# A change to a kernel

A Trainium2 kernel in raw Bass. Each change is traced through the code before it is run; then its result is given, and at the end why.

## The inputs

From the reference program:

~~~python
D_MODEL = 1024
BATCH = 1
SEQ = 1024
DEPTH = 1
DEC_BATCH = 8
DEC_SEQ = 1
PAST_LEN = 8192
PAGE_SIZE = 128
D_MIX = 2 * D_MODEL
D_SSD = D_MIX // 2
SSD_HEAD_DIM = 64
SSD_HEADS = D_SSD // SSD_HEAD_DIM
SSD_STATE = 128
SSD_GROUPS = 2
CONV_K = 4
SSD_CONV_DIM = D_SSD + 2 * SSD_GROUPS * SSD_STATE
D_MLSTM = D_MIX - D_SSD
MLSTM_HEADS = 4
MLSTM_DK = D_MLSTM // MLSTM_HEADS
MLSTM_DV = D_MLSTM // MLSTM_HEADS
CHUNK = 128
PEER_HEADS = 8
PEER_NKEYS = 128
PEER_EXPERTS = PEER_NKEYS * PEER_NKEYS
PEER_DKEY = 256
PEER_TOPK = 16
PEER_BLOCK = 256
ALPHA = (2.0 * DEPTH) ** 0.25
BETA = (8.0 * DEPTH) ** -0.25
LN_EPS = 1e-5
IN_SPLITS = (D_SSD, SSD_CONV_DIM, SSD_HEADS, D_MLSTM, D_MLSTM, D_MLSTM, MLSTM_HEADS, MLSTM_HEADS)
IN_COLS = sum(IN_SPLITS)
kernel_name = 'hybrid_ssd_mlstm_peer_step'
~~~

The reference program's inputs, by name, type and shape:

~~~text
x_prompt: float32 [1, 1024, 1024]
x_sample: float32 [8, 1, 1024]
state_ssd: float32 [1, 8, 16, 64, 128]
state_ssd_conv: float32 [1, 8, 3, 1536]
state_mlstm_c: float32 [1, 8, 4, 256, 256]
state_mlstm_n: float32 [1, 8, 4, 256]
state_mlstm_m: float32 [1, 8, 4]
state_mlstm_conv: float32 [1, 8, 3, 1024]
w_in: float32 [1, 1024, 5656]
conv_ssd_w: float32 [1, 4, 1536]
conv_ssd_b: float32 [1, 1536]
dt_bias: float32 [1, 16]
a_log: float32 [1, 16]
d_skip: float32 [1, 16]
ssd_norm_g: float32 [1, 1024]
conv_m_w: float32 [1, 4, 1024]
conv_m_b: float32 [1, 1024]
w_mq: float32 [1, 4, 256, 256]
w_mk: float32 [1, 4, 256, 256]
b_igate: float32 [1, 4]
b_fgate: float32 [1, 4]
mlstm_norm_g: float32 [1, 4, 256]
w_out: float32 [1, 2048, 1024]
ln1_g: float32 [1, 1024]
ln1_b: float32 [1, 1024]
peer_wq: float32 [1, 1024, 2048]
peer_keys: float32 [1, 8, 2, 128, 128]
peer_u: float32 [1, 16384, 1024]
peer_v: float32 [1, 16384, 1024]
ln2_g: float32 [1, 1024]
ln2_b: float32 [1, 1024]
~~~

## The kernel

This version passes the check below. Parts that the changes do not touch are left out, as marked.

~~~python
import concourse.bass as bass
from concourse import mybir
from concourse.alu_op_type import AluOpType as ALU
from contextlib import ExitStack
import numpy as np
P = 128
D = 1024
KD = D // P
SEQ = 1024
CH = 128
NCH = SEQ // CH
NSMP = 8
NTOK = SEQ + NSMP
NPAD = SEQ + CH
NH, HD, NST, NG = 16, 64, 128, 2
MH, DK = 4, 256
KT = DK // P
NCT = 20
BT0, CT0, UT0 = 8, 10, 12
PH, NK, TOPK = 8, 128, 16
NE = NK * NK
NHC = 2 * PH
# ... lines 23 to 25 left out
TN = NTOK // 3
ALPHA = 2.0 ** 0.25
# ... lines 28 to 33 stand in the diff
    def __init__(self, eng, sem, base=0, plain=None):
        self.eng, self.sem, self.base, self.plain, self.n = eng, sem, base, plain, 0
    def link(self, ins):
        ins.then_inc(self.sem, 1)
        self.n += 1
        self.eng.wait_ge(self.sem, self.base + self.n)
# ... lines 40 to 42 left out
def steps(eng, n, first=0):
# ... lines 44 to 53 left out
def free(eng, sem, value):
    if not isinstance(value, int) or value > 0:
        eng.wait_ge(sem, value)
def build(nc, a, o):
    f32, f32r = mybir.dt.float32, mybir.dt.float32r
    ACT = mybir.ActivationFunctionType
    def dram(name, shape, dt=f32):
        return nc.dram_tensor(name, shape, dt).ap()
    cht_d = dram("cht_d", (NCH, P, NCT, CH))
    chs_d = dram("chs_d", (P, NCT, NSMP))
    tok_d = dram("tok_d", (6, NTOK, 512))
    rows_d = dram("rows_d", (NCH, NROW, CH))
    rows_s_d = dram("rows_s_d", (NROW, NSMP))
    wp_d = dram("wp_d", (NHC, P, KD, NK))
    mixt_d = dram("mixt_d", (NPAD // CH, P, 16, CH))
    bc_d = dram("bc_d", (NSMP, 4, P))
    ych_d = dram("ych_d", (P, 8, NSMP))
    top = ExitStack()
    with top:
# ... lines 73 to 80 left out
        PB = top.enter_context(nc.psum_tensor("PB", [P, 8, 512], f32))
        ident = top.enter_context(nc.sbuf_tensor("ident", [P, P], f32))
        def two(b):
            return PB[:, b:b + 2, :].rearrange("p a n -> p (a n)")
        s_pre = nc.alloc_semaphore(name="scan_preloaded")
        with ExitStack() as ctx:
            def sb(name, shape, dt=f32):
                return ctx.enter_context(nc.sbuf_tensor(name, shape, dt))
            with ExitStack() as early:
                def sbe(name, shape):
                    return early.enter_context(nc.sbuf_tensor(name, shape, f32))
# ... lines 92 to 101 left out
            with ExitStack() as tok:
                def sbt(name, shape, dt=f32):
                    return tok.enter_context(nc.sbuf_tensor(name, shape, dt))
# ... lines 105 to 464 left out
                    def split(parts, src, half, done, n):
                        pool.sem_inc(s_go, 1)
                        nc.gpsimd.tensor_copy(parts[0][:, :, :], src).then_inc(half, 1)
                        pool.wait_ge(half, n)
                        nc.gpsimd.tensor_tensor(parts[1][:, :, :], src, parts[0][:, :, :].bitcast(f32), ALU.subtract).then_inc(done, 1)
# ... lines 470 to 582 left out
        end_phase()
# ... lines 584 to 598 stand in the diff
    B = NSMP
    def sb(name, shape, dt=f32):
        return ctx.enter_context(nc.sbuf_tensor(name, shape, dt))
    def sb2(name, shape):
        return [sb(f"{name}{q}", shape) for q in range(2)]
    wmq, wmk, rb, cht, rows_all = pre
    rows = rows_all[0:NROW, :]
# ... lines 606 to 612 stand in the diff
    def heads(ap, n):
        return ap.rearrange("p (h n) -> p h n", n=n)
    def wide(ap, n):
        return ap.unsqueeze(2).to_broadcast([ap.shape[0], ap.shape[1], n])
    gs, gm, dsk = sb("gs", [P, D]), sb("gm", [P, D]), sb("dsk", [P, NH])
    maskp, onec = sb("maskp", [P, CH]), sb("onec", [P, 1])
    zo = sb("zo", [P, 4, 512])
# ... lines 620 to 625 left out
    xtok, xdt, xdec, dx = (sb(n, [P, D]) for n in ("xtok", "xdt", "xdec", "dx"))
    kw = sb("kw", [P, D])
    hT, cst, nst = sb("hT", [P, D]), sb("cst", [P, MH * KT, DK + 1]), sb("nst", [P, MH * KT])
    ysb, yst, sq, og = (sb(n, [P, D]) for n in ("ysb", "yst", "sq", "og"))
    nx, num = sb("nx", [P, MH, DK + 1]), sb("num", [P, MH, DK + 1])
# ... lines 631 to 638 stand in the diff
    cs, vb = [cs0, sb("cs1", [P, MH * KT, DK])], [vb0, sb("vb1", [P, D])]
# ... lines 640 to 657 stand in the diff
    DVE_LINKS = 9
    def gate_y(ch, r, z, y):
        ch.link(V.tensor_tensor(y, y, z, ALU.mult))
        V.tensor_tensor_reduce(out=sq[0:r, :], in0=y, in1=y, scale=1.0 / D, scalar=EPS,
                               op0=ALU.mult, op1=ALU.add, accum_out=rs[0:r, 0:1])
# ... lines 663 to 667 left out
    def head_out(dve, ch, r, em, n, y, num, qn, den, og, meanwhile=None):
# ... lines 669 to 689 left out
        V.tensor_tensor(heads(mix[0:r, D:2 * D], DK), num[:, :, 0:DK], heads(og, DK), ALU.mult).then_inc(s["dve_mix"], 1)
    def root(act, r, n):
        act.wait_ge(s["dve_var"], n + 1)
        S.activation(rs[0:r, :], rs[0:r, :], ACT.Ln).then_inc(s["act_ln"], 1)
        act.wait_ge(s["act_ln"], n + 1)
        S.activation(rs[0:r, :], rs[0:r, :], ACT.Exp, scale=-0.5).then_inc(s["act_rs"], 1)
    def mix_transposes(pe, r, n):
        pe.wait_ge(s["dve_mix"], n + 1)
        for j in range(16):
            last = T.transpose(PB[:, 4 + j // 4, (j % 4) * CH:(j % 4) * CH + r], mix[0:r, j * P:(j + 1) * P], ident[0:r, 0:r])
        last.then_inc(s["pe_tr"], 1)
# ... lines 701 to 719 stand in the diff
        @block.sync
        def _(sp):
            for i, q in pairs():
# ... lines 723 to 734 left out
                else:
                    sp.dma_start(rb[:, :, :].rearrange("p r t -> p (r t)"), rows_d[i, 0:R_DT, :].rearrange("r t -> (r t)").partition_broadcast(P)).then_inc(s["rb"], 16)
# ... lines 737 to 743 stand in the diff
                    sp.dma_start(dsk[:, :], a["d_skip"].partition_broadcast(P)).then_inc(s["w"], 16)
# ... lines 745 to 747 left out
                if i == 0:
                    sp.dma_start(chs[:, :, :], chs_d[:, UT0:NCT, :]).then_inc(ss["ld"], 16)
# ... lines 750 to 757 stand in the diff
                sp.dma_start(vb[q][:, :].rearrange("p (j n) -> p j n", j=2),
                             tok_d[2:4, bass.ds(i + SEQ, 1), :].rearrange("j b n -> (j b) n").partition_broadcast(P)).then_inc(s_in[q], 16)
                free(sp, s["dve_mix"], i)
                sp.sem_inc(s["passed"], 1)
# ... lines 762 to 768 left out
            sp.wait_ge(ss["outer"], NCH - 1)
# ... lines 770 to 795 stand in the diff
                            last = T.matmul(PB[32 * h:32 * h + B, bank, 0:DK], chs[:, h * KT + k, :], w[:, h, k, :],
                                            start=k == 0, stop=k == KT - 1, tile_position=(0, 32 * h))
                last.then_inc(ss["qk"], 1)
            def sample_turn():
                pe.wait_ge(ss["qkr"], 1)
                for w in range(2):
# ... lines 802 to 813 stand in the diff
                free(pe, s["dve_c1"], i)
                pe.wait_ge(s["rows"], 16 * (i + 1))
                pe.sem_inc(s["passed"], 1)
# ... lines 817 to 838 left out
                pe.sem_inc(s["passed"], 1)
# ... lines 840 to 854 left out
                for h in range(NH):
                    last = T.matmul(two(0)[:, h * HD:(h + 1) * HD], L[:, h, :], xdt[:, h * HD:(h + 1) * HD], start=True, stop=True)
# ... lines 857 to 862 stand in the diff
                pe.wait_ge(s["dve_att"], i + 1)
                if i:
# ... lines 865 to 870 stand in the diff
                last.then_inc(s["pe_hn"], 1)
                pe.wait_ge(s["dve_y"], i + 1)
# ... lines 873 to 878 stand in the diff
# ... lines 879 to 889 left out
                pe.wait_ge(s["dve_num"], i + 1)
# ... lines 891 to 929 stand in the diff
                for h in range(MH):
                    last = S.copy(qkr[32 * h:32 * h + B, :, :], PB[32 * h:32 * h + B, 6:8, 0:DK])
                last.then_inc(ss["qkr"], 1)
                act.wait_ge(ss["qkt"], 1)
                def turned(w):
# ... lines 935 to 947 stand in the diff
# ... lines 948 to 982 left out
                else:
# ... lines 984 to 991 stand in the diff
# ... lines 992 to 997 left out
                    for k in range(KT):
# ... lines 999 to 1028 stand in the diff
            pool.wait_ge(s["mask"], 1)
# ... lines 1030 to 1032 left out
            for i, q in pairs():
# ... lines 1034 to 1042 left out
                G.tensor_tensor(heads(dx[:, :], HD), heads(xtok[:, :], HD), wide(dsk[:, :], HD), ALU.mult).then_inc(s["pool_dx"], 1)
                pool.wait_ge(s["act_small"], i + 1)
                free(pool, s["pe_hn"], i)
                G.tensor_tensor(heads(xdec[:, :], HD), heads(xdt[:, :], HD), wide(e_de[q][:, :], HD), ALU.mult).then_inc(s["pool_xdec"], 1)
                pool.wait_ge(s["zo"], 32 * (i + 1))
                free(pool, s["dve_mix"], i)
# ... lines 1049 to 1070 stand in the diff
                V.tensor_tensor(pr[:, :, :], ns[:, :, :], qs, ALU.mult).then_inc(ss["cur"], 1)
                dve.wait_ge(ss["cur"], 1)
# ... lines 1073 to 1078 stand in the diff
                dve.wait_ge(s["act_xt"], i + 1)
                free(dve, s["pe_y"], i)
                free(dve, s["pool_xdec"], i)
                V.tensor_tensor(heads(xdt[:, :], HD), heads(xtok[:, :], HD), wide(cols[q][:, R_DT:R_DT + NH], HD), ALU.mult).then_inc(s["dve_xdt"], 1)
# ... lines 1083 to 1092 left out
                V.tensor_tensor(L[:, NH:NH + MH, :], L[:, NH:NH + MH, :], heads(PB[:, 2, :], CH), ALU.mult).then_inc(s["dve_att"], 1)
                if i == 0:
# ... lines 1095 to 1103 stand in the diff
                dve.wait_ge(s["pe_hn"], i + 1)
                V.tensor_tensor(hT[:, :], hT[:, :], two(6), ALU.add).then_inc(s["dve_h"], 1)
# ... lines 1106 to 1110 left out
                dve.wait_ge(s["act_nx"], i + 1)
# ... lines 1112 to 1117 stand in the diff
                    last.then_inc(s["dve_" + done], 1)
                dve.wait_ge(s["dve_num"], i + 1)
# ... lines 1120 to 1138 stand in the diff
    ORDER = (0, 1, 5, 6, 2, 7, 3, 4, 8)
# ... lines 1140 to 1151 left out
    def dram(name, shape, dt=f32):
        return nc.dram_tensor(name, shape, dt).ap()
# ... lines 1154 to 1186 left out
    with ExitStack() as ctx:
        def sb(name, shape, dt=f32):
            return ctx.enter_context(nc.sbuf_tensor(name, shape, dt))
        with ExitStack() as first:
            first.enter_context(nc.sbuf_tensor("wo_hold", [P, 16, D], f32))
            wp = first.enter_context(nc.sbuf_tensor("wp", [P, NHC, KD, NK], f32))
        with ExitStack() as second:
            def sb2(name, shape):
                return second.enter_context(nc.sbuf_tensor(name, shape, f32))
# ... lines 1196 to 1215 left out
        wd, hg = sb("wd", [P, 2, TD]), sb("hg", [P, 2, TD])
# ... lines 1217 to 1226 stand in the diff
        pos = sb("pos", [P, PH, TOPK], u32)
# ... lines 1228 to 1234 stand in the diff
        res = sb("res", [P, 4, PH, TOPK])
        topv = res[:, 0, :, :]
        res_ix = res[:, 3, :, :].rearrange("p h k -> p (h k)").bitcast(u32)
        exf = sb("exf", [P, PH, TOPK])
# ... lines 1239 to 1244 stand in the diff
        dg, fold = sb("dg", [P, 2, 2, 64]), sb("fold", [P, 64])
        x1g_a, acc_a = sb("x1g", [P, D]), sb("acc", [P, D])
# ... lines 1247 to 1265 left out
        s_mt = [sem(f"mixt{n}") for n in range(2)]
# ... lines 1267 to 1281 left out
        with nc.Block() as block:
# ... lines 1283 to 1290 stand in the diff
                    if p == 1:
                        sp.wait_ge(s["x1c"], 1)
                    free(sp, s["x1t"], p)
                    free(sp, s["x1st"], 16 * (p - 1))
                    sp.dma_start(x1[:, :], a["x_tok"][tok(ORDER[p]), :]).then_inc(s["xr"], 16)
                def wide(dst, name, done):
                    sp.dma_start(dst, a[name].partition_broadcast(P)).then_inc(done, 16)
# ... lines 1298 to 1351 left out
                def load_xs(n):
# ... lines 1353 to 1368 stand in the diff
                    q, at = background(t)
# ... lines 1370 to 1478 left out
                    pool.sem_inc(s["passed"], 1)
# ... lines 1480 to 1491 left out
                    pool.sem_inc(s["passed"], 1)
# ... lines 1493 to 1508 left out
                        pool.sem_inc(s["passed"], 1)
# ... lines 1510 to 1512 left out
                    pool.sem_inc(s["passed"], 1)
                    gather(vbf[:, b, :], "peer_v", ixs[:, b:b + 1], s_vs[b])
            @block.vector
            def _(dve):
                ch = Chain(dve, c_p, 0, s["passed"])
                def norm1(p, step):
                    if step == 0:
                        dve.wait_ge(s["mixg"], 4 * p + 1)
                        dve.wait_ge(s["xr"], 16 * (p + 1))
                        V.scalar_tensor_tensor(x1[:, :], x1[:, :], ALPHA, two(2), ALU.mult, ALU.add).then_inc(s["stt"], 1)
                        dve.wait_ge(s["stt"], p + 1)
                    elif step == 1:
                        V.bn_stats(st6[:, 0, :], x1[:, 0:512])
                        ch.link_plain(V.bn_stats(st6[:, 1, :], x1[:, 512:D]))
                    elif step == 2:
                        ch.link(V.bn_aggr(mv[:, :], st6[:, :, :]))
                        V.tensor_scalar(mv[:, 1:2], mv[:, 1:2], EPS, None, ALU.add).then_inc(s["var"], 1)
                    elif step == 3:
                        dve.wait_ge(s["sq"], p + 1)
                        ch.link(V.reciprocal(mv[:, 1:2], mv[:, 1:2]))
                    elif step == 4:
                        dve.wait_ge(s["gl1"], 16)
                        V.scalar_tensor_tensor(x1[:, :], x1[:, :], mv[:, 0:1], gb1[:, :], ALU.subtract, ALU.mult).then_inc(s["mulg"], 1)
                        dve.wait_ge(s["mulg"], p + 1)
                    else:
                        dve.wait_ge(s["gl2"], 16)
                        V.scalar_tensor_tensor(x1[:, :], x1[:, :], mv[:, 1:2], gb2[:, :], ALU.mult, ALU.add).then_inc(s["x1"], 1)
# ... lines 1540 to 1545 left out
                    dve.sem_inc(s["passed"], 1)
# ... lines 1547 to 1638 left out
                        V.tensor_scalar(mv7[:, 1:2], mv7[:, 1:2], EPS, None, ALU.add).then_inc(s["yvar"], 1)
# ... lines 1640 to 1652 left out
                        V.scalar_tensor_tensor(acc[r], x1g[r], ALPHA, two(0), ALU.mult, ALU.add).then_inc(s["ysum"], 1)
                    else:
                        V.tensor_tensor(acc[r], acc[r], two(0), ALU.add).then_inc(s["ysum"], 1)
# ... lines 1656 to 1673 left out
                def u_low(b, x):
# ... lines 1675 to 1680 stand in the diff
                V.memset(ones4[:, :], TOPK - 1)
                V.tensor_tensor(fold[:, :], ident[:, 0:64], ident[:, 64:128], ALU.add)
# ... lines 1683 to 1693 stand in the diff
# ... lines 1694 to 1805 left out
            def _(act):
# ... lines 1807 to 1972 left out
                act.wait_ge(s["stored"], 16 * (NCH + 2))
# ... lines 1974 to 1980 stand in the diff
                        free(pe, s["stt"], p)
                    for h in range(2):
                        last = T.matmul(PB[:, 2 + h, :], mt[:, m % 2, j % 4, :], wo[:, j, h * 512:(h + 1) * 512], start=j == 0, stop=j == 15)
                    if j % 4 == 3:
                        last.then_inc(s["mixg"], 1)
                def transposes(p):
                    pe.wait_ge(s["x1"], p + 1)
                    free(pe, s["scc"], 4 * p)
                    pe.sem_inc(s["passed"], 1)
                    for j in range(KD):
                        last = T.transpose(PB[:, 6 + j // 4, (j % 4) * CH:(j % 4 + 1) * CH], x1[:, j * P:(j + 1) * P], ident[:, :])
# ... lines 1992 to 2002 stand in the diff
# ... lines 2003 to 2008 left out
                    pe.sem_inc(s["passed"], 1)
# ... lines 2010 to 2024 left out
                def block_v(b):
# ... lines 2026 to 2030 left out
                    for d in range(ND):
                        for n in range(2):
                            last = T.matmul(PB[:, 2 * d + n, :], wd[:, b % 2, d * CH:(d + 1) * CH], vbd[b % 8][:, n * 512:(n + 1) * 512],
# ... lines 2034 to 2046 stand in the diff
                for t in range(SD):
# ... lines 2048 to 2089 left out
                        pe.sem_inc(s["passed"], 1)
# ... lines 2091 to 2107 left out
                        pe.sem_inc(s["passed"], 1)
# ... lines 2109 to 2179 left out
    outs = {"y": (NTOK, D), "conv_p": (NCT, P, 3), "conv_s": (NCT, P, 3, NSMP), "p_ssd": (P, D),
            "p_c": (P, MH * KT, DK), "p_n": (P, MH * KT), "p_m": (MH, 1), "s_ssd": (NSMP, NH * HD, NST),
            "s_c": (NSMP, MH * DK, DK), "s_n": (P, MH * KT, NSMP), "s_m": (MH, NSMP)}
# ... lines 2183 to 2188 left out
    for name, shape in outs.items():
# ... lines 2190 to 2205 left out
~~~

## The check

Each version is built for the chip and then run in the instruction-level simulator with its race detector on. The run must end, and the outputs must be finite and agree with the reference within bounds. A version can fail by a data race, a semaphore race, a deadlock, NaN or inf, wrong values, a read of memory that it has not written, or a refusal by the build. The simulator fills memory that was never written with NaN and refuses most reads of bytes that still belong to an earlier tile.

## Change 1, to the kernel above

~~~diff
--- before.py
+++ after.py
@@ -28,6 +28,8 @@
 EPS = 1e-5
 BIG = 1e30
 NEG = -3e38
+MT_AT = 156288
+MIX_GAP = (MT_AT - 98944) // 4
 R_NACS, R_M, R_WLOG, R_DT, R_G, R_MT, NROW = 0, 16, 20, 24, 40, 44, 48
 NB = 4
 class Chain:
@@ -584,15 +586,18 @@
         s_wo = [nc.alloc_semaphore(name=f"w_out{n}") for n in range(4)]
         with ExitStack() as late:
             wo = late.enter_context(nc.sbuf_tensor("wo", [P, 16, D], f32))
-            mt0 = late.enter_context(nc.sbuf_tensor("mt0", [P, 12, CH], f32))
+            wp0 = late.enter_context(nc.sbuf_tensor("wp_first", [P, 4, KD, NK], f32))
+            late.enter_context(nc.sbuf_tensor("late_gap", [P, MIX_GAP], f32))
+            first = [late.enter_context(nc.sbuf_tensor(n, shape, f32))
+                     for n, shape in (("mt", [P, 2, 4, CH]), ("x1", [P, D]), ("x1T", [P, KD, CH]), ("gb1", [P, D]), ("gb2", [P, D]))]
         with ExitStack() as ctx:
-            build_scan(nc, a, o, ctx, sem, PB, ident, two, wo, s_wo, s_pre, pre, mt0, cht_d, chs_d, ych_d, tok_d, rows_d, rows_s_d, mixt_d)
+            build_scan(nc, a, o, ctx, sem, PB, ident, two, wo, s_wo, s_pre, pre, wp0, first, wp_d, cht_d, chs_d, ych_d, tok_d, rows_d, rows_s_d, mixt_d)
         end_phase()
         build_peer(nc, a, o, locals())
 def pairs():
     for i in range(NCH):
         yield i, i % 2
-def build_scan(nc, a, o, ctx, sem, PB, ident, two, wo, s_wo, s_pre, pre, mt0, cht_d, chs_d, ych_d, tok_d, rows_d, rows_s_d, mixt_d):
+def build_scan(nc, a, o, ctx, sem, PB, ident, two, wo, s_wo, s_pre, pre, wp0, first, wp_d, cht_d, chs_d, ych_d, tok_d, rows_d, rows_s_d, mixt_d):
     f32 = mybir.dt.float32
     ACT = mybir.ActivationFunctionType
     V, S, G, T = nc.vector, nc.scalar, nc.gpsimd, nc.tensor
@@ -606,7 +611,10 @@
     sb("wmq_hold", [P, MH, KT, DK]), sb("wmk_hold", [P, MH, KT, DK])
     sb("rb_hold", [P, R_DT, CH])
     vb0, cs0 = sb("vb0", [P, D]), sb("cs0", [P, MH * KT, DK])
-    sb("rows_hold", [P, CH]), sb("states_gap", [P, 8 * NST + 3 * P])
+    sb("rows_hold", [P, CH])
+    rsb, qkr, chs = sb("rsb", [P, NROW, B]), sb("qkr", [P, 2, DK]), sb("chs", [P, NCT - UT0, B])
+    onesq, gch = sb("onesq", [P, P]), sb("gch", [P, 8])
+    sb("states_gap", [P, 8 * NST + 3 * P - NROW * B - 2 * DK - (NCT - UT0) * B - P - 8])
     sb("cht_hold", [P, NCT, CH])
     qT, kT = sb("qT", [P, MH * KT, CH]), sb("kT", [P, MH * KT, CH])
     L = sb("L", [P, NH + MH, CH])
@@ -631,8 +639,6 @@
     den = sb("den", [P, 8])
     stt, mv, rs = sb("stt", [P, MH, 6]), sb("mv", [P, MH, 2]), sb("rs", [P, 5])
     mix, mixT = sb("mix", [P, 2 * D]), sb("mixT", [P, 16, CH])
-    chs = sb("chs", [P, NCT - UT0, B])
-    rsb = sb("rsb", [P, NROW, B])
     scl = sb("scl", [P, 20, B])
     wos, ks, qs = (scl[:, lo:hi, :] for lo, hi in ((0, 4), (4, 12), (12, 20)))
     wss = sb("wss", [P, MH, B])
@@ -640,18 +646,22 @@
     t4 = sb("t4s", [P, MH * KT, DK])
     ns, pr = sb("ns", [P, 8, B]), sb("pr", [P, 8, B])
     ych = sb("ych", [P, 8, B])
-    nrow = sb("nrow", [P, DK])
-    qkr = sb("qkr", [P, 2, DK])
-    e_ems, den_s = sb("e_ems", [B, MH]), sb("den_s", [B, 8])
-    z_s, o_s, y_s, num_s = dx[0:B, :], xdt[0:B, :], xtok[0:B, :], yst[0:B, :]
-    num_d = nc.dram_tensor("num_d", (B, D), f32).ap()
+    qsm = sb("qsm", [P, B * (B * MH * KT + 1)])
+    numr, orow, grow = sb("numr", [P, DK]), sb("orow", [P, DK]), sb("grow", [P, DK])
+    emr, denr, rsr = sb("emr", [P, 1]), sb("denr", [P, 2]), sb("rsr", [P, 1])
+    sttr, mvr = sb("sttr", [P, 6]), sb("mvr", [P, 2])
+    ysq, rsy = sb("ysq", [P, 8, B]), sb("rsy", [P, B])
+    mixs = sb("mixs", [P, 16, B])
+    mt0 = sb("mt0", [P, 16, CH])
+    z_s = t4[0:B, 0:4, :]
+    mte, x1e, _, g1e, b1e = first
     s = {n: sem("scan_" + n) for n in (
         "w wqk setup mask rows ch rb v zo pe_a pe_b pe_bk act_k pe_kk pe_st pe_tr pe_y pe_ys pe_hn pe_ni pe_nx pe_c1 pe_c2 "
         "act_xt act_small act_l act_qk act_l2 act_mt act_nx pool_l pool_arg pool_xdec pool_dx pool_hs pool_og "
         "dve_xdt dve_kw dve_mm dve_att dve_y dve_ys dve_h dve_num dve_var act_ln act_rs dve_c1 dve_c2 dve_mix "
-        "outs stored passed pad mt0").split()}
+        "outs stored passed mt0 x0 mt1 wp0 mix0").split()}
     ss = {n: sem("smp_" + n) for n in (
-        "ld zo qk qkr qkt qkc exp arg nst cur outer c_new num numc num_out num_in den end").split()}
+        "ld zeroed pad z_turned y2 ysum yvar yln yrs qk qkr qkt qkc exp arg nst cur outer c_new num numc den den_kept var ln rs mix turned kept stored").split()}
     s_in = [sem(f"smp_states_loaded{q}") for q in range(2)]
     s_out = [sem(f"smp_states_stored{q}") for q in range(2)]
     c_d, c_p = sem("dve_chain_scan"), sem("dve_chain_smp")
@@ -701,19 +711,16 @@
     def mix_store(act, r, n):
         act.wait_ge(s["pe_tr"], n + 1)
         free(act, s["stored"], 16 * n)
-        if r < CH:
-            act.wait_ge(s["pad"], 1)
         for j in range(4):
             last = S.copy(mixT[:, 4 * j:4 * j + 4, 0:r], PB[:, 4 + j, :].rearrange("p (a n) -> p a n", n=CH)[:, :, 0:r])
         last.then_inc(s["act_mt"], 1)
         act.wait_ge(s["act_mt"], n + 1)
         act.dma_start(mixt_d[n], mixT[:, :, :]).then_inc(s["stored"], 16)
-    def sample_stores(eng, n):
-        eng.wait_ge(ss["numc"], n + 1)
-        for h in range(MH):
-            eng.dma_start(num_d[n:n + 1, h * DK:(h + 1) * DK], nrow[32 * h + n:32 * h + n + 1, :]).then_inc(ss["num_out"], 16)
+    def sample_store(eng, n):
         eng.wait_ge(ss["c_new"], n + 1)
         eng.dma_start(o["s_c"][bass.ds(n, 1)].rearrange("b (j p) v -> p (b j) v", p=P), cs[n % 2][:, :, :]).then_inc(s_out[n % 2], 16)
+    def quarter(ap, h):
+        return ap[32 * h:32 * h + B]
     def by_head(ap):
         return ap.rearrange("p (h k) b -> p h k b", k=KT)
     with nc.Block() as block:
@@ -737,7 +744,14 @@
                     free(sp, s["pe_ys"], i)
                     sp.dma_start(cht[:, :, :], cht_d[i]).then_inc(s["ch"], 16)
                 if i >= 2:
-                    sample_stores(sp, i - 2)
+                    sample_store(sp, i - 2)
+                if i == 2:
+                    for h in range(MH):
+                        sp.dma_start(quarter(orow, h), tok_d[4 + h // 2, SEQ:NTOK, h % 2 * DK:h % 2 * DK + DK]).then_inc(ss["ld"], 16)
+                        sp.dma_start(quarter(grow, h), a["mlstm_g"][h * DK:(h + 1) * DK].partition_broadcast(B)).then_inc(ss["ld"], 16)
+                if i == 3:
+                    sp.wait_ge(s["stored"], 16)
+                    sp.dma_start(mt0[:, :, :], mixt_d[0]).then_inc(s["mt0"], 16)
                 if i == 0:
                     sp.dma_start(gs[:, :], a["ssd_g"].partition_broadcast(P)).then_inc(s["w"], 16)
                     sp.dma_start(gm[:, :], a["mlstm_g"].partition_broadcast(P)).then_inc(s["w"], 16)
@@ -750,8 +764,12 @@
                     sp.dma_start(rsb[:, :, :], rows_s_d.partition_broadcast(P)).then_inc(ss["ld"], 16)
                     sp.dma_start(ns[:, :, :], a["n_state"]).then_inc(ss["ld"], 16)
                     sp.dma_start(ych[:, :, :], ych_d).then_inc(ss["ld"], 16)
-                    sp.dma_start(e_ems[:, :], rows_s_d[R_MT:R_MT + MH, :].rearrange("h b -> b h"),
-                                  allow_slow_non_contiguous=True).then_inc(ss["ld"], 16)
+                    sp.dma_start(z_s.rearrange("b (j x) n -> b j (x n)", j=2), tok_d[0:2, SEQ:NTOK, :].rearrange("j t n -> t j n")).then_inc(ss["ld"], 16)
+                    sp.dma_start(gch[:, :], a["ssd_g"].rearrange("(j p) -> p j", p=P), allow_slow_non_contiguous=True).then_inc(ss["ld"], 16)
+                    sp.wait_ge(ss["zeroed"], 1)
+                    sp.dma_start(mixt_d[NCH].rearrange("p j t -> p (j t)"), cst[:, :, :].rearrange("p j n -> p (j n)")[:, 0:16 * CH]).then_inc(ss["pad"], 16)
+                    for h in range(MH):
+                        sp.dma_start(quarter(emr, h), rows_s_d[R_MT + h, :].unsqueeze(1), allow_slow_non_contiguous=True).then_inc(ss["ld"], 16)
                 free(sp, s_out[q], 16 * (i // 2))
                 free(sp, ss["outer"], i - 1)
                 sp.dma_start(cs[q][:, :, :], a["c_state"][bass.ds(i, 1)].rearrange("b (j p) v -> p (b j) v", p=P)).then_inc(s_in[q], 16)
@@ -770,26 +788,32 @@
             late_w_out(1)
             sp.wait_ge(s["pe_b"], NCH)
             late_w_out(0)
+            sample_store(sp, NCH - 2)
             sp.wait_ge(s["dve_y"], NCH)
-            sp.wait_ge(s["pe_y"], NCH)
-            sp.wait_ge(s["pool_xdec"], NCH)
-            for dst, j in ((z_s, 0), (o_s, 4)):
-                sp.dma_start(dst.rearrange("p (j n) -> p j n", j=2),
-                             tok_d[j:j + 2, SEQ:NTOK, :].rearrange("j t n -> t j n")).then_inc(ss["zo"], 16)
             sp.wait_ge(s["pe_ys"], NCH)
+            sp.wait_ge(ss["num"], NCH - 1)
             sp.wait_ge(s_out[0], 16 * NCH // 2)
             late_w_out(2)
             sp.wait_ge(s["pe_nx"], NCH)
             late_w_out(3)
-            sp.wait_ge(s["pe_ni"], NCH)
-            sp.wait_ge(s["stored"], 16)
-            sp.dma_start(mt0[:, :, :], mixt_d[0, :, 0:12, :]).then_inc(s["mt0"], 16)
-            sp.wait_ge(s["mt0"], 16)
-            sp.wait_ge(s_wo[3], 16)
+            sp.wait_ge(s["dve_mix"], NCH)
+            sp.dma_start(x1e[:, :], a["x_tok"][0:CH, :]).then_inc(s["x0"], 16)
+            sp.dma_start(g1e[:, :], a["ln1_g"].partition_broadcast(P)).then_inc(s["x0"], 16)
+            sp.dma_start(mte[:, 0, :, :], mixt_d[1, :, 0:4, :]).then_inc(s["mt1"], 16)
+            for j in range(4):
+                sp.dma_start(wp0[:, j, :, :], wp_d[j]).then_inc(s["wp0"], 16)
+            sp.wait_ge(s["pe_tr"], NCH)
+            sp.dma_start(b1e[:, :], a["ln1_b"].partition_broadcast(P)).then_inc(s["x0"], 16)
+            sp.wait_ge(s["x0"], 48)
+            sp.wait_ge(s["mt1"], 16)
+            sp.wait_ge(s["wp0"], 64)
         @block.tensor
         def _(pe):
             def sample_start():
-                pe.wait_ge(ss["ld"], 16 * 5)
+                pe.wait_ge(ss["ld"], 16 * 10)
+                for j in range(8):
+                    last = T.transpose(PB[:, 4, j * B:(j + 1) * B], z_s.rearrange("b j n -> b (j n)")[:, j * P:(j + 1) * P], ident[0:B, 0:B])
+                last.then_inc(ss["z_turned"], 1)
                 for k in range(KT):
                     for w, bank in ((wmq, 6), (wmk, 7)):
                         for h in range(MH):
@@ -802,12 +826,13 @@
                     for e in range(KT):
                         last = T.transpose(PB[:, 2, (w * KT + e) * P:(w * KT + e + 1) * P], qkr[:, w, e * P:(e + 1) * P], ident[:, :])
                 last.then_inc(ss["qkt"], 1)
-            def sample_num(n):
+            def sample_num(n, bank=2):
                 pe.wait_ge(ss["c_new"], n + 1)
                 for e in range(2):
                     for k in range(KT):
                         for h in range(MH):
-                            last = T.matmul(PB[32 * h:32 * h + B, 2, e * P:(e + 1) * P], qs[:, h * KT + k, :],
+                            j = (n * MH * KT + h * KT + k) * B
+                            last = T.matmul(PB[32 * h:32 * h + B, bank, e * P:(e + 1) * P], qsm[:, j:j + B],
                                             cs[n % 2][:, h * KT + k, e * P:(e + 1) * P], start=k == 0, stop=k == KT - 1, tile_position=(0, 32 * h))
                 last.then_inc(ss["num"], 1)
             for i, q in pairs():
@@ -857,6 +882,8 @@
                 last.then_inc(s["pe_y"], 1)
                 free(pe, s["act_mt"], i)
                 free(pe, s["dve_h"], i)
+                if i == 0:
+                    pe.wait_ge(ss["y2"], 1)
                 for g in range(NG):
                     last = T.matmul(PB[:, 4 + g, :], cht[:, CT0 + g, :], hT[:, g * 512:(g + 1) * 512], start=True, stop=True)
                 last.then_inc(s["pe_ys"], 1)
@@ -865,6 +892,7 @@
                     sample_num(i - 1)
                 else:
                     sample_turn()
+                    T.matmul(PB[:, 3, 320:384], onesq[:, :], ysq[:, :, :].rearrange("p a b -> p (a b)"), start=True, stop=True).then_inc(ss["ysum"], 1)
                 pe.wait_ge(s["pool_xdec"], i + 1)
                 for g in range(NG):
                     last = T.matmul(PB[:, 6 + g, :], btok[:, g * NST:(g + 1) * NST], xdec[:, g * 512:(g + 1) * 512], start=True, stop=True)
@@ -873,6 +901,7 @@
                 free(pe, ss["numc"], i)
                 if i == 0:
                     pe.wait_ge(ss["qkc"], 1)
+                    pe.wait_ge(ss["yvar"], 1)
                 for h in range(MH):
                     for k in range(KT):
                         last = T.matmul(PB[:, h, 0:DK + 1], qT[:, h * KT + k, :], cst[:, h * KT + k, :], start=k == 0, stop=k == KT - 1)
@@ -891,39 +920,36 @@
                 for j in range(4, 8):
                     last = T.matmul(PB[:, j, 0:DK + 1], kw[:, j * P:(j + 1) * P], v1[:, j // KT, :], start=True, stop=True)
                 last.then_inc(s["pe_c2"], 1)
+            def first_mix(lo, hi):
+                for j in range(lo, hi):
+                    if j % 4 == 0:
+                        pe.wait_ge(s_wo[j // 4], 16)
+                    for h in range(2):
+                        last = T.matmul(PB[:, 2 + h, :], mt0[:, j, :], wo[:, j, h * 512:(h + 1) * 512], start=j == 0, stop=j == 15)
+                return last
             pe.wait_ge(s["dve_c1"], NCH)
-            sample_num(NCH - 1)
-            pe.wait_ge(s["dve_c2"], NCH)
+            pe.wait_ge(s["mt0"], 16)
             for h in range(MH):
                 for k in range(KT):
-                    T.matmul(PB[0:B, 0, h:h + 1], pr[:, h * KT + k, :], onec[:, :], start=k == 0, stop=k == KT - 1)
-            for j in range(8):
-                last = T.transpose(two(4)[0:B, j * P:(j + 1) * P], ych[:, j, :], ident[:, :])
+                    last = T.matmul(PB[32 * h:32 * h + B, 1, 0:1], pr[:, h * KT + k, :], onec[:, :], start=k == 0, stop=k == KT - 1, tile_position=(0, 32 * h))
             last.then_inc(ss["den"], 1)
-            def first_mix(j):
-                if j % 4 == 0:
-                    pe.wait_ge(s_wo[j // 4], 16)
-                for h in range(2):
-                    T.matmul(PB[:, 2 + h, :], mt0[:, j, :], wo[:, j, h * 512:(h + 1) * 512], start=j == 0, stop=False)
-            pe.wait_ge(s["mt0"], 16)
-            pe.wait_ge(ss["numc"], NCH)
-            for j in range(3):
-                first_mix(j)
-            pe.wait_ge(ss["end"], 1)
+            first_mix(0, 4)
+            sample_num(NCH - 1, 0)
+            first_mix(4, 6)
             mix_transposes(pe, P, NCH - 1)
-            for j in range(3, 9):
-                first_mix(j)
-            pe.wait_ge(s["act_mt"], NCH)
-            mix_transposes(pe, B, NCH)
-            for j in range(9, 12):
-                first_mix(j)
+            pe.wait_ge(ss["mix"], 1)
+            for e in range(KT):
+                last = T.transpose(PB[:, 1, (e + 1) * P:(e + 2) * P], numr[:, e * P:(e + 1) * P], ident[:, :])
+            last.then_inc(ss["turned"], 1)
+            first_mix(6, 16).then_inc(s["mix0"], 1)
+            pe.wait_ge(s["mix0"], 1)
         @block.scalar
         def _(act):
             S.preload_act_table_set("natural_log_exp_and_others")
             def sample_start():
-                act.wait_ge(ss["ld"], 16 * 5)
+                act.wait_ge(ss["ld"], 16 * 10)
                 S.activation(wos, rsb[:, R_WLOG:R_WLOG + MH, :], ACT.Exp)
-                S.activation(e_ems[:, :], e_ems[:, :], ACT.Exp, scale=-1.0)
+                S.activation(emr[:, :], emr[:, :], ACT.Exp, scale=-1.0)
                 act.wait_ge(ss["arg"], 1)
                 S.activation(wss[:, :, :], wss[:, :, :], ACT.Exp).then_inc(ss["exp"], 1)
                 act.wait_ge(ss["qk"], 1)
@@ -935,13 +961,6 @@
                     return PB[:, 2, w * DK:(w + 1) * DK].rearrange("p (k h x) -> p h k x", k=KT, h=MH)[:, :, :, 0:B]
                 S.copy(by_head(qs), turned(0))
                 S.activation(by_head(ks), turned(1), ACT.Copy, scale=DK ** -0.5).then_inc(ss["qkc"], 1)
-            def sample_out(n):
-                act.wait_ge(ss["num"], n + 1)
-                free(act, ss["num_out"], 64 * n)
-                S.copy(nrow[:, :], PB[:, 2, 0:DK]).then_inc(ss["numc"], 1)
-                act.wait_ge(ss["numc"], n + 1)
-                if n >= NCH - 2:
-                    sample_stores(act, n)
             act.wait_ge(s["setup"], 1)
             for i, q in pairs():
                 act.wait_ge(s["pe_a"], i + 1)
@@ -984,8 +1003,11 @@
                     mix_store(act, P, i - 1)
                 act.wait_ge(ss["cur"], 1)
                 act.wait_ge(s_in[q], 32 * ((i - q) // 2 + 1))
-                if i:
-                    sample_out(i - 1)
+                if i == 1:
+                    act.wait_ge(ss["yvar"], 1)
+                    S.activation(rsy[:, :], rsy[:, :], ACT.Ln).then_inc(ss["yln"], 1)
+                    act.wait_ge(ss["yln"], 1)
+                    S.activation(rsy[:, :], rsy[:, :], ACT.Exp, scale=-0.5).then_inc(ss["yrs"], 1)
                 free(act, ss["c_new"], i)
                 for h in range(MH):
                     if h == 2:
@@ -999,30 +1021,33 @@
                         j = h * KT + k
                         last = S.activation(t4[:, j, :], vb[q][:, h * DK:(h + 1) * DK], ACT.Copy, scale=ks[:, j, i:i + 1])
                 last.then_inc(ss["outer"], 1)
+            act.wait_ge(ss["den"], 1)
+            S.copy(denr[:, 0:1], PB[:, 1, 0:1]).then_inc(ss["den_kept"], 1)
             root(act, P, NCH - 1)
-            sample_out(NCH - 1)
-            act.wait_ge(ss["den"], 1)
-            act.wait_ge(s["dve_num"], NCH)
-            act.wait_ge(s["pool_dx"], NCH)
-            act.wait_ge(s["dve_xdt"], NCH)
-            act.wait_ge(ss["num_out"], 64 * NCH)
-            act.dma_start(num_s, num_d[:, :]).then_inc(ss["num_in"], 16)
-            S.copy(den_s[:, 0:4], PB[0:B, 0, 0:4])
-            S.copy(y_s, two(4)[0:B, :]).then_inc(ss["end"], 1)
+            act.dma_start(o["p_ssd"], hT[:, :]).then_inc(s["outs"], 16)
+            act.dma_start(o["s_n"], ns[:, :, :]).then_inc(s["outs"], 16)
             act.wait_ge(s["dve_c2"], NCH)
             S.copy(nst[:, :].unsqueeze(2), cst[:, :, DK:DK + 1]).then_inc(ss["nst"], 1)
-            act.dma_start(o["p_ssd"], hT[:, :]).then_inc(s["outs"], 16)
             act.dma_start(o["p_c"], cst[:, :, 0:DK]).then_inc(s["outs"], 16)
             act.wait_ge(ss["nst"], 1)
             act.dma_start(o["p_n"], nst[:, :]).then_inc(s["outs"], 16)
-            act.dma_start(o["s_n"], ns[:, :, :]).then_inc(s["outs"], 16)
+            sample_store(act, NCH - 1)
+            act.wait_ge(ss["var"], 1)
+            S.activation(rsr[:, :], rsr[:, :], ACT.Ln).then_inc(ss["ln"], 1)
+            act.wait_ge(ss["ln"], 1)
+            S.activation(rsr[:, :], rsr[:, :], ACT.Exp, scale=-0.5).then_inc(ss["rs"], 1)
             mix_store(act, P, NCH - 1)
-            root(act, B, NCH)
-            mix_store(act, B, NCH)
+            act.wait_ge(ss["turned"], 1)
+            S.copy(mixs[:, 8:16, :].rearrange("p (h k) b -> p h k b", k=KT),
+                   PB[:, 1, P:3 * P].rearrange("p (k h x) -> p h k x", k=KT, h=MH)[:, :, :, 0:B]).then_inc(ss["kept"], 1)
+            act.wait_ge(ss["kept"], 1)
+            act.wait_ge(ss["pad"], 16)
+            act.dma_start(mixt_d[NCH, :, :, 0:B], mixs[:, :, :], allow_slow_non_contiguous=True).then_inc(ss["stored"], 16)
             act.wait_ge(s["outs"], 64)
             for q in range(2):
                 act.wait_ge(s_out[q], 16 * B // 2)
-            act.wait_ge(s["stored"], 16 * (NCH + 1))
+            act.wait_ge(s["stored"], 16 * NCH)
+            act.wait_ge(ss["stored"], 16)
         @block.gpsimd
         def _(pool):
             G.memset(maskp[:, :], 0.0).then_inc(s["mask"], 1)
@@ -1049,22 +1074,28 @@
                 G.tensor_tensor(og[:, :], zo[:, 2:4, :].rearrange("p a n -> p (a n)"), gm[:, :], ALU.mult).then_inc(s["pool_og"], 1)
                 pool.wait_ge(s["pe_ys"], i + 1)
                 G.tensor_tensor(heads(hT[:, :], HD), heads(hT[:, :], HD), wide(e_hd[q][:, :], HD), ALU.mult).then_inc(s["pool_hs"], 1)
-            pool.wait_ge(ss["zo"], 32)
-            G.tensor_tensor(o_s, o_s, gm[0:B, :], ALU.mult).then_inc(s["pool_og"], 1)
         @block.vector
         def _(dve):
             V.memset(onec[:, :], 1.0)
             V.memset(hT[:, :], 0.0)
             V.memset(cst[:, :, :], 0.0)
             V.memset(qkr[:, :, :], 0.0)
+            V.memset(onesq[:, :], 1.0)
+            for tile in (qsm, numr, orow, grow):
+                V.memset(tile[:, :], 0.0)
+            V.memset(emr[:, :], 0.0).then_inc(ss["zeroed"], 1)
             V.memset(v1[:, :, DK:DK + 1], 1.0).then_inc(s["setup"], 1)
             dve.wait_ge(s["setup"], 1)
             cp = Chain(dve, c_p, 0, s["passed"])
             def sample_start():
-                dve.wait_ge(ss["ld"], 16 * 5)
+                dve.wait_ge(ss["ld"], 16 * 10)
                 V.tensor_tensor(wss[:, :, :], rsb[:, R_G:R_G + MH, :], rsb[:, R_M:R_M + MH, :], ALU.subtract).then_inc(ss["arg"], 1)
+                dve.wait_ge(ss["z_turned"], 1)
+                cp.link(V.tensor_tensor(ych[:, :, :], ych[:, :, :], PB[:, 4, 0:64].rearrange("p (a b) -> p a b", b=B), ALU.mult))
+                V.tensor_tensor(ysq[:, :, :], ych[:, :, :], ych[:, :, :], ALU.mult).then_inc(ss["y2"], 1)
                 dve.wait_ge(ss["exp"], 1)
                 dve.wait_ge(ss["qkc"], 1)
+                V.tensor_copy(qsm[:, :].rearrange("p (n x) -> p n x", n=B)[:, :, 0:MH * KT * B:B], qs.rearrange("p j b -> p b j"))
                 cp.link(V.tensor_tensor(by_head(ks), by_head(ks), wss[:, :, :].unsqueeze(2).to_broadcast([P, MH, KT, B]), ALU.mult))
                 cp.link(V.tensor_tensor(by_head(ns[:, :, :]), by_head(ns[:, :, :]), wos.unsqueeze(2).to_broadcast([P, MH, KT, B]), ALU.mult))
                 cp.link(V.tensor_tensor(ns[:, :, :], ns[:, :, :], ks, ALU.add))
@@ -1073,6 +1104,11 @@
             def sample_end(n):
                 dve.wait_ge(ss["outer"], n + 1)
                 V.tensor_tensor(cs[n % 2][:, :, :], cs[n % 2][:, :, :], t4[:, :, :], ALU.add).then_inc(ss["c_new"], 1)
+            def sample_sum(n, bank=2):
+                dve.wait_ge(ss["num"], n + 1)
+                if n:
+                    dve.wait_ge(ss["numc"], n)
+                V.tensor_tensor(numr[:, :], numr[:, :], PB[:, bank, 0:DK], ALU.add).then_inc(ss["numc"], 1)
             z = zo[:, 0:2, :].rearrange("p a n -> p (a n)")
             for i, q in pairs():
                 ch = Chain(dve, c_d, DVE_LINKS * i, s["passed"])
@@ -1095,9 +1131,21 @@
                     sample_start()
                 if i:
                     sample_end(i - 1)
+                if i == 3:
+                    dve.wait_ge(ss["yrs"], 1)
+                    dve.wait_ge(ss["ld"], 16 * 18)
+                    cp.link(V.tensor_tensor(ych[:, :, :], ych[:, :, :], rsy[:, :].unsqueeze(1).to_broadcast([P, 8, B]), ALU.mult))
+                    V.tensor_tensor(mixs[:, 0:8, :], ych[:, :, :], wide(gch[:, :], B), ALU.mult)
+                    cp.link(V.tensor_tensor(orow[:, :], orow[:, :], grow[:, :], ALU.mult))
                 dve.wait_ge(s["pe_y"], i + 1)
                 dve.wait_ge(s["pool_dx"], i + 1)
                 V.tensor_tensor(ysb[:, :], two(0), dx[:, :], ALU.add).then_inc(s["dve_y"], 1)
+                if i:
+                    sample_sum(i - 1)
+                else:
+                    dve.wait_ge(ss["ysum"], 1)
+                    cp.link(V.tensor_reduce(rsy[:, :], PB[:, 3, 320:384].rearrange("p (a b) -> p b a", b=B), mybir.AxisListType.X, ALU.add))
+                    V.tensor_scalar(rsy[:, :], rsy[:, :], 1.0 / D, EPS, ALU.mult, ALU.add).then_inc(ss["yvar"], 1)
                 dve.wait_ge(s["pe_ys"], i + 1)
                 V.tensor_tensor(heads(yst[:, :], HD), heads(two(4), HD), wide(e_ea[q][:, :], HD), ALU.mult).then_inc(s["dve_ys"], 1)
                 dve.wait_ge(s["pool_hs"], i + 1)
@@ -1112,6 +1160,8 @@
                 V.tensor_tensor(num[:, :, :], PB[:, 4:8, 0:DK + 1], nx[:, :, :], ALU.add).then_inc(s["dve_num"], 1)
                 for half, done in ((0, "c1"), (1, "c2")):
                     dve.wait_ge(s["pe_" + done], i + 1)
+                    if i == 0 and half == 0:
+                        dve.wait_ge(ss["pad"], 16)
                     for h in (2 * half, 2 * half + 1):
                         last = V.scalar_tensor_tensor(cst[:, 2 * h:2 * h + 2, :], cst[:, 2 * h:2 * h + 2, :], e_wo[q][:, h:h + 1],
                                                       PB[:, 2 * h:2 * h + 2, 0:DK + 1], ALU.mult, ALU.add)
@@ -1120,19 +1170,27 @@
                 head_out(dve, ch, P, e_em[q][:, :], i, ysb[:, :], num[:, :, :], num[:, :, DK], den[:, :], og[:, :],
                          (lambda: sample_end(NCH - 1)) if i == NCH - 1 else None)
                 assert ch.n == DVE_LINKS, ch.n
-            dve.wait_ge(s["dve_mix"], NCH)
-            dve.wait_ge(ss["end"], 1)
-            dve.wait_ge(ss["zo"], 32)
-            gate_y(cp, B, z_s, y_s)
-            dve.wait_ge(ss["num_in"], 16)
-            head_out(dve, cp, B, e_ems[:, :], NCH, y_s, heads(num_s, DK), den_s[:, 0:4], den_s[:, :], o_s)
-            dve.wait_ge(s["stored"], 16 * NCH)
-            V.memset(mixT[:, :, :], 0.0).then_inc(s["pad"], 1)
+            dve.wait_ge(ss["den_kept"], 1)
+            cp.link(V.scalar_tensor_tensor(denr[:, 1:2], denr[:, 0:1], -1.0, denr[:, 0:1], ALU.mult, ALU.max))
+            cp.link(V.tensor_tensor(denr[:, 1:2], denr[:, 1:2], emr[:, :], ALU.max))
+            cp.link(V.reciprocal(denr[:, 1:2], denr[:, 1:2]))
+            V.tensor_tensor(denr[:, 0:1], denr[:, 1:2], denr[:, 1:2], ALU.mult)
+            sample_sum(NCH - 1, 0)
+            dve.wait_ge(ss["numc"], NCH)
+            cp.link(V.bn_stats(sttr[:, :], numr[:, :]))
+            cp.link(V.bn_aggr(mvr[:, :], sttr[:, :]))
+            cp.link(V.tensor_tensor(rsr[:, :], mvr[:, 1:2], denr[:, 0:1], ALU.mult))
+            V.tensor_scalar(rsr[:, :], rsr[:, :], EPS, None, ALU.add).then_inc(ss["var"], 1)
+            dve.wait_ge(ss["rs"], 1)
+            cp.link(V.tensor_tensor(rsr[:, :], rsr[:, :], denr[:, 1:2], ALU.mult))
+            cp.link(V.tensor_scalar(numr[:, :], numr[:, :], mvr[:, 0:1], rsr[:, :], ALU.subtract, ALU.mult))
+            V.tensor_tensor(numr[:, :], numr[:, :], orow[:, :], ALU.mult).then_inc(ss["mix"], 1)
 def build_peer(nc, a, o, L_):
     f32, f32r, u32 = mybir.dt.float32, mybir.dt.float32r, mybir.dt.uint32
     ACT = mybir.ActivationFunctionType
     X = mybir.AxisListType.X
-    PB, ident, two, sem, wo, s_wo = (L_[k] for k in ("PB", "ident", "two", "sem", "wo", "s_wo"))
+    PB, ident, two, sem, wo, wp0 = (L_[k] for k in ("PB", "ident", "two", "sem", "wo", "wp0"))
+    mt, x1, x1T, gb1, gb2 = L_["first"]
     mixt_d, wp_d = (L_[k] for k in ("mixt_d", "wp_d"))
     V, S, T = nc.vector, nc.scalar, nc.tensor
     GATHERED, DENSE, SAMPLE = 5, (5, 6, 7), 8
@@ -1217,10 +1275,7 @@
         wgs = sb("wgs", [P, NSMP, NSMP])
         sb("spare", [P, 4 * TD - NSMP * NSMP])
         work = sb("work", [P, 2 * D])
-        mt = sb("mt", [P, 2, 4, CH])
-        x1 = sb("x1", [P, D])
-        x1T = sb("x1T", [P, KD, CH])
-        gb1, gb2 = sb("gb1", [P, D]), sb("gb2", [P, D])
+        sb("first_hold", [P, 2 * 4 * CH + 4 * D])
         vals = sb("vals", [P, NHC, TOPK])
         idx = sb("idx", [P, NHC, TOPK], u32)
         idf = idx[:, :, :].bitcast(f32)
@@ -1228,7 +1283,6 @@
         pa = sb("pa", [P, PH, TOPK], u32)
         paf = (pos[:, :, :].bitcast(f32), pa[:, :, :].bitcast(f32))
         iof = sb("iof", [P, P])
-        iou = work[:, 0:P].bitcast(mybir.dt.int32)
         starts = sb("starts", [P, TOPK])
         io = iof[:, 0:TOPK]
         ones4 = sb("ones4", [P, TOPK], u32)
@@ -1239,6 +1293,7 @@
         sg = sb("sg", [P, PH])
         st6, mv = sb("st6", [P, 2, 6]), sb("mv1", [P, 2])
         ub, vbf = sb("ub", [P, NB, D]), sb("vbf", [P, NB, D])
+        iou = vbf[:, 0, 0:P].bitcast(mybir.dt.int32)
         gix = [sb(f"gix{n}", [P, 2, PH, TOPK]) for n in range(2)]
         gixv = [sb(f"gixv{n}", [P, HK], u32)[:, :] for n in range(2)]
         hid, wg, wgv = sb("hid", [P, 2, TOPK]), sb("wg", [P, 2, TOPK]), sb("wgv", [P, 2, TOPK])
@@ -1283,8 +1338,8 @@
             @block.sync
             def _(sp):
                 def load_mt(p, g):
-                    m = 4 * p + g - 3
-                    free(sp, s["mixg"], m - 1)
+                    m = 4 * (p - 1) + g
+                    free(sp, s["mixg"], m)
                     sp.dma_start(mt[:, m % 2, :, :],
                                  mixt_d[ORDER[p], :, 4 * g:4 * g + 4, :]).then_inc(s_mt[m % 2], 16)
                 def load_x(p):
@@ -1353,16 +1408,19 @@
                     sp.dma_start(x1s[n % len(x1s)], x1_d[SEQ + n, :].partition_broadcast(P)).then_inc(s_xs[n % len(x1s)], 16)
                 def load_wp(j):
                     sp.dma_start(wp[:, j, :, :], wp_d[j]).then_inc(s_wp[j // 4], 16)
-                load_mt(0, 3)
-                load_x(0)
-                wide(gb1[:, :], "ln1_g", s["gl1"])
-                wide(gb2[:, :], "ln1_b", s["gl2"])
-                load_mt(1, 0)
-                for j in range(NHC):
+                sp.sem_inc(s["xr"], 16)
+                sp.sem_inc(s["gl1"], 16)
+                sp.sem_inc(s["gl2"], 16)
+                sp.sem_inc(s_mt[0], 16)
+                for j in range(4, 8):
                     load_wp(j)
                 load_mt(1, 1)
+                for j in range(8, 12):
+                    load_wp(j)
+                load_mt(1, 2)
+                for j in range(12, 16):
+                    load_wp(j)
                 load_x(1)
-                load_mt(1, 2)
                 load_mt(1, 3)
                 load_mt(2, 0)
                 for t in range(SD):
@@ -1675,6 +1733,11 @@
                     dve.wait_ge(s["utc"], 2 * b + x + 1)
                     V.tensor_tensor(uts[:, b % 2, 1, 4 * x:4 * x + 4, :].rearrange("p k e -> p (k e)"), PB[:, 7, :],
                                     uts[:, b % 2, 0, 4 * x:4 * x + 4, :].rearrange("p k e -> p (k e)").bitcast(f32), ALU.subtract).then_inc(s["utl"], 1)
+                for step in range(6):
+                    norm1(0, step)
+                dve.wait_ge(s["x1"], 1)
+                V.tensor_copy(x1g_a[:, :], x1[:, :]).then_inc(s["x1c"], 1)
+                dve.wait_ge(s["x1c"], 1)
                 dve.wait_ge(s["iou"], 1)
                 V.tensor_copy(iof[:, :], iou).then_inc(s["iota"], 1)
                 dve.wait_ge(s["iota"], 1)
@@ -1683,11 +1746,6 @@
                 for n, first_of in enumerate((0, 16, 32, 40, 48, 52, 56, 60, 64, 66, 68, 70, 72, 74, 76, 78)):
                     last = V.memset(starts[:, n:n + 1], float(first_of))
                 ch.link(last)
-                for step in range(6):
-                    norm1(0, step)
-                dve.wait_ge(s["x1"], 1)
-                V.tensor_copy(x1g_a[:, :], x1[:, :]).then_inc(s["x1c"], 1)
-                dve.wait_ge(s["x1c"], 1)
                 for step in range(8):
                     pick(0, 0, step)
                 for t in range(SLOTS):
@@ -1974,7 +2032,7 @@
             @block.tensor
             def _(pe):
                 def mix(p, j):
-                    m = 4 * p + j // 4 - 3
+                    m = 4 * (p - 1) + j // 4
                     if j % 4 == 0:
                         pe.wait_ge(s_mt[m % 2], 16 * (m // 2 + 1))
                     if j == 0:
@@ -1992,11 +2050,11 @@
                     last.then_inc(s["x1t"], 1)
                 def score(p, i):
                     n, kk = i // KD, i % KD
-                    if p == 0 and kk == 0:
+                    if p == 0 and kk == 0 and n:
                         pe.wait_ge(s_wp[n], 16 * 4)
                     if i == 0:
                         pe.wait_ge(s["x1tc"], p + 1)
-                    last = T.matmul(PB[:, 4 + n, :].rearrange("p (h n) -> p h n", h=4), x1T[:, kk, :], wp[:, 4 * n:4 * n + 4, kk, :],
+                    last = T.matmul(PB[:, 4 + n, :].rearrange("p (h n) -> p h n", h=4), x1T[:, kk, :], wp[:, 4 * n:4 * n + 4, kk, :] if n else wp0[:, :, kk, :],
                                     start=kk == 0, stop=kk == KD - 1)
                     if kk == KD - 1:
                         last.then_inc(s["sco"], 1)
@@ -2034,13 +2092,13 @@
                                             start=b == 0, stop=b == NBLK - 1)
                         if d == ND - 1 or b == NBLK - 1:
                             last.then_inc(s["g2"], 1)
-                pe.wait_ge(s_wo[3], 16)
-                for j in range(12, 16):
-                    mix(0, j)
+                pe.sem_inc(s["mixg"], 1)
+                for j in range(3):
+                    mix(1, j)
                 transposes(0)
                 for i in range(16):
                     score(0, i)
-                for j in range(16):
+                for j in range(3, 16):
                     mix(1, j)
                 for i in range(16, 32):
                     score(0, i)
~~~

### Trace

1. Hunks in order.
- Constants: `MT_AT`, `MIX_GAP`.
- Late stack: `wp0` behind `wo`, a gap, then `first` (mt, x1, x1T, gb1, gb2).
- Scan tiles: `rsb, qkr, chs, onesq, gch` go into `states_gap`. New `qsm, numr, orow, grow, mixs, mt0` and small ones.
- Stores: `sample_stores` becomes `sample_store`, with its `numc` wait gone.
- SP: new loads at i = 0, 2, 3 and in the tail.
- PE: z transposes (bank 4), `ysum` (bank 3), `qsm` operand, new tail in banks 0 to 3.
- ACT: `sample_out` removed, `rsy` root, new tail.
- Pool: sample `o_s` removed.
- DVE: `sample_sum`, channel-layout norm, new tail.
- Peer: mix numbering, `first_hold`, `iou` in `vbf`, `wp0` for j < 4, mix 0 gone.

2. Space and overlay. 98944 - 65536 - 16384 = 17024, where `wo` begins. wmq 8192, wmk 8192, rb 12288, vb0 4096, cs0 8192, rows 512, gap 5632, cht 10240, qT 4096, kT 4096 end at 82560, exactly the end of `wo`. `L` then starts where `wp0` starts. The five tiles in the gap take 1536+2048+256+512+32 = 4384 of 5632 bytes, and the gap shrinks by that amount. `wp0` (82560 to 98944) covers L, gs and part of gm. Its load follows `dve_mix` NCH, and L, gs, gm are used before that increment.

3. `first` starts at 156288. Lines 620 to 625 are left out, so the sum needs their size. If 156288 is `sq`, then og follows, nx and num end near 172704, small tiles near 172896, then mix. The waits fit that layout. Taking mix at 172896: mix and mixT to 189280, scl and wss to 190048, cs1 and vb1 to 202336, t4 210528, ns, pr, ych 211296, qsm 213376, three rows 216448, small tiles 216896, mixs 217408, mt0 225600. The partition has 229376 bytes; it fits with about 3.7 KiB left on that assumed base.

4. `ss["ld"]`: chs, rsb, ns, ych, z, gch are 6, emr adds 4, giving 160. At i = 2, 8 more give 288 = 16·18. Can the later eight satisfy the waits for 160? SP first waits `c_new` 1, which follows all three engines' waits for 160. No.

5. Zeroing and pad. `zeroed` rides the emr memset, behind cst, qsm, orow, grow. SP waits it before the pad DMA reads cst (2048 of 2056 elements) and before emr is loaded. DVE's first cst update waits `pad` 16. All closed.

6. i = 0 cycle check. DVE: att, then z product (waits `z_turned`), `y2`, then waits `qkc`. PE: `pe_ys` waits `y2`, waits `dve_att`, turn (`qkt`), `ysum`. ACT: `qkc` after `qkt`. DVE passes, reads bank 3, gives `yvar`, and PE's nx into banks 0 to 3 waits it. No cycle. Bank 4: DVE reads it before `y2`, and `pe_ys` writes it after. Earlier tenants of banks 3 and 4 are in omitted lines. t4: z is read before `cur`, and ACT writes t4 after `cur`.

7. qsm arithmetic: entries n·65 + 8j; the matmul window starts at n·64 + 8j, so the nonzero is column n. For n = 0, 3, 7 that is 0, 3, 7. Only row 32h + n gets the product. Are rows 8 to 31 of each quadrant poison? The read of bank 2 spans all partitions, which hold attention values already written; bank 0 at n = 7 holds c1 results. They are finite, and orow is zero there.

8. cs reuse. The old SP store waited `numc` n+1; now only `c_new`. At i = 2 SP waits c_new 1, s_out[0] 16, outer 1, pe_ys 2, then overwrites cs0. PE's `sample_num(0)` reads cs0 just after `pe_ys` 2. None of the printed waits implies `num` 1. Does another SP wait? Lines 723 to 734 and 745 to 747 precede the load and are left out; v1, which PE reads in c1/c2 after `sample_num`, must be reloaded by someone, and its free wait would cover this if placed there. The printed lines do not decide it. For the tail the wait `num` NCH-1 is explicit. This stays the open risk.

9. Bank 2: `sample_sum(i-1)` gives numc = i, and nx waits `free(pe, ss["numc"], i)`. For i = 1 and i = 7 the counts are 1 and 7. `sample_num` follows `dve_att`, so bank 2 is free for it.

10. Tail. `dve_c1` NCH frees banks 0 to 3. den goes to bank 1 and ACT copies it (`den_kept`); num 8 goes to bank 0; `first_mix` uses 2 and 3. numr transposes enter bank 1 after `mix`, behind `den_kept`. ACT waits den before root; den needs only dve_c1 NCH and mt0, so head_out is not blocked in a cycle. SP's `sample_store(6)` waits c_new 7 and brings s_out[0] to 64. outs is 4 stores = 64; stored is 128.

11. Formula: 1/d squared times variance plus EPS, root, times 1/d, minus the mean, times o·g. This equals normalising num/d. SSD: sum of squares /D + EPS, channel j·128+p, matches gch. mixs 8+2h+k from (k h x) matches. mt slot 0 reads mixt_d[1]; is it stored? ACT's mix_store(6) before the last root waits stored 96, so yes.

12. Peer counts. PE gives mixg 1; group m ends at m+2. norm1(p) needs 4p+1: for p = 1, m = 3 gives 5. `load_mt` waits mixg m, so group m-2 is done; m = 2 waits 2. PE reaches it after scores 0 to 15, which need s_wp[1], loaded before. mix(1,0) waits `stt` 1 before overwriting banks 2 and 3. xr, gl1, gl2, s_mt[0] are raised by hand; s_wp[0] is no longer waited in `score`. iou in vbf is read before any picked index allows a gather.

13. Weighing: arithmetic, counts and tail order agree. The riskiest new access is the cs reload against `sample_num(i-2)`. No printed line orders it, though an omitted v1 wait plausibly does. Semaphore totals and the peer offset of `first_hold` cannot be formed. The forecast is a pass, with a data race as the main alternative.

Verdict before the run: it passes the check (chance of passing: 64 in 100).

### Result

The version passed the check. It also gave the right result on a Trainium2 chip.

## Why change 1 passed

A near version failed with a data race:

~~~text
RaceCondition: Single-core race (core 0)
WRITE(wo) without proper synchronization with prior op READ(cs0) which is PE instruction #3868, but this WRITE is only synchronized with PE instructions through #3867. The current op is SDMA packets on HWDGE queue of SP (qSPDynamicHW) engines 0,1,2,3,4,5,6,7,8,9,10,11,12,13,14,15 (#247 on engine 0).
Prior Instruction I-4592 :  PE Matmult wait:S[smp_c_new]>=7 out=[dt.float32@PB_set+1024:[[4096, 8], [1, 128]]] in=[dt.float32@cs0_set:[[2048, 128], [1, 128]], dt.float32@qsm_set+384:[[520, 128], [1, 8]]] start_tensor_calc=True stop_tensor_calc=False tile_size=(128, 32) tile_position=(0, 0) 
[cut]
~~~

From that version to this one:

~~~diff
--- before.py
+++ after.py
@@ -792,4 +792,5 @@
             sp.wait_ge(s["dve_y"], NCH)
             sp.wait_ge(s["pe_ys"], NCH)
+            sp.wait_ge(ss["num"], NCH - 1)
             sp.wait_ge(s_out[0], 16 * NCH // 2)
             late_w_out(2)
@@ -1283,5 +1284,4 @@
         paf = (pos[:, :, :].bitcast(f32), pa[:, :, :].bitcast(f32))
         iof = sb("iof", [P, P])
-        iou = work[:, 0:P].bitcast(mybir.dt.int32)
         starts = sb("starts", [P, TOPK])
         io = iof[:, 0:TOPK]
@@ -1294,4 +1294,5 @@
         st6, mv = sb("st6", [P, 2, 6]), sb("mv1", [P, 2])
         ub, vbf = sb("ub", [P, NB, D]), sb("vbf", [P, NB, D])
+        iou = vbf[:, 0, 0:P].bitcast(mybir.dt.int32)
         gix = [sb(f"gix{n}", [P, 2, PH, TOPK]) for n in range(2)]
         gixv = [sb(f"gixv{n}", [P, HK], u32)[:, :] for n in range(2)]
~~~

The easiest place to break is the tail load `late_w_out(2)`, because `wo` overlays the scan's tiles. Counted from `wmq_hold`, 8192 + 8192 + 12288 + 4096 bytes put `cs0` at 32768 to 40960. A quarter of `wo` is 16384 bytes, so quarter 2 (32768 to 49152) covers all of `cs0`. That `late_w_out(2)` loads that quarter is likely, since its body is left out.

The last reader of `cs0` on PE is `sample_num(6)`, issued in the last trip after the `pe_ys` matmuls. `sp.wait_ge(s["pe_ys"], NCH)` therefore stops just short of it, and `s_out[0]` covers only the store's read. `sp.wait_ge(ss["num"], NCH - 1)` waits for 7, which the last matmul of `sample_num(6)` raises.

The near version lacked that line. Its message names exactly this pair: WRITE(wo) against READ(cs0), with wait `smp_c_new`>=7 and `qsm` offset 384 = 6·64, so n = 6, and PE covered only through #3867 while the read is #3868. The rule, from the message, is that a DMA overwrite needs a wait that covers the last PE reader. The move of `iou` also differs, but the message says nothing of it.

The trace in hindsight. The forecast was right. Step 8 decided it: "For the tail the wait `num` NCH-1 is explicit." It did not derive that `wo` quarter 2 covers `cs0`, which is why that wait is needed.

Step 8's guess about a `v1` wait rests on left-out lines. The pass shows only that the detector found the in-loop reload of `cs` ordered, not by which line. Step 3 assumed that `sq` starts at 156288, step 6 left earlier tenants of banks 3 and 4 open, and step 13 left the offset of `first_hold` open. The pass settles these as to the outcome: the build accepted the space and no conflict was reported.

To carry over. When a late load overlays a scan tile and the tile's store no longer waits for the reader on PE (here `sample_store` dropped the `numc` wait), compute which slice covers the tile and check that the load waits on the last matmul that reads it, not on an earlier PE semaphore or on the tile's store alone.
